# A change to a kernel

A Trainium2 kernel in Tile. Each change is traced through the code before it is run; then its result is given, and at the end why.

## The inputs

From the reference program:

~~~python
D_MODEL = 1024
BATCH = 1
SEQ = 256
DEPTH = 2
N_META = 16
BLOCK = 128
N_A_LAYERS = DEPTH // 2
N_B_LAYERS = DEPTH - N_A_LAYERS
CONV_WIDTH = 31
N_HEADS = 8
HEAD_DIM = D_MODEL // (2 * N_HEADS)
V_DIM = 2 * HEAD_DIM
ROT_DIM = HEAD_DIM // 4
ROPE_THETA = 500000.0
PEER_HEADS = 8
PEER_KEYS = 128
PEER_EXPERTS = PEER_KEYS * PEER_KEYS
PEER_HALF = 128
PEER_QDIM = 2 * PEER_HALF
PEER_TOPK = 16
PEER_CHUNK = 128
EPS = 1e-6
kernel_name = "yoco_conformer_diffattn_peer"
_drawn_inputs = setup_inputs
def setup_inputs(seed: int = 0) -> dict:
    key = jax.random.key(seed)
    ks = jax.random.split(key, 32)
    D = D_MODEL
    nrm = lambda k, shape, scale: jax.random.normal(k, shape, jnp.float32) * scale
    gain = lambda k, shape: 1.0 + 0.01 * jax.random.normal(k, shape, jnp.float32)
    return {
        "x": nrm(ks[0], (BATCH, SEQ, D), 1.0),
        "meta_tokens": nrm(ks[1], (N_META, D), 1.0),
        "a_norm_g": gain(ks[2], (N_A_LAYERS, D)),
        "a_pw1_w": nrm(ks[3], (N_A_LAYERS, D, 2 * D), D ** -0.5),
        "a_pw1_b": nrm(ks[4], (N_A_LAYERS, 2 * D), 0.01),
        "a_dw_w": nrm(ks[5], (N_A_LAYERS, CONV_WIDTH, D), CONV_WIDTH ** -0.5),
        "a_dw_b": nrm(ks[6], (N_A_LAYERS, D), 0.01),
        "a_ln_g": gain(ks[7], (N_A_LAYERS, D)),
        "a_ln_b": nrm(ks[8], (N_A_LAYERS, D), 0.01),
        "a_pw2_w": nrm(ks[9], (N_A_LAYERS, D, D), D ** -0.5),
        "a_pw2_b": nrm(ks[10], (N_A_LAYERS, D), 0.01),
        "kv_norm_g": gain(ks[11], (D,)),
        "w_kv": nrm(ks[12], (D, 2 * N_HEADS * HEAD_DIM + N_HEADS * V_DIM), D ** -0.5),
        "b_norm_g": gain(ks[13], (N_B_LAYERS, D)),
        "b_wq": nrm(ks[14], (N_B_LAYERS, D, 2 * N_HEADS * HEAD_DIM), D ** -0.5),
        "b_lambda_q1": nrm(ks[15], (N_B_LAYERS, HEAD_DIM), 0.1),
        "b_lambda_k1": nrm(ks[16], (N_B_LAYERS, HEAD_DIM), 0.1),
        "b_lambda_q2": nrm(ks[17], (N_B_LAYERS, HEAD_DIM), 0.1),
        "b_lambda_k2": nrm(ks[18], (N_B_LAYERS, HEAD_DIM), 0.1),
        "b_subln_g": gain(ks[19], (N_B_LAYERS, V_DIM)),
        "b_wo": nrm(ks[20], (N_B_LAYERS, N_HEADS * V_DIM, D), D ** -0.5),
        "f_norm_g": gain(ks[21], (DEPTH, D)),
        "f_wq": nrm(ks[22], (DEPTH, D, PEER_HEADS * PEER_QDIM), D ** -0.5),
        "f_subkey1": nrm(ks[23], (DEPTH, PEER_KEYS, PEER_HALF), PEER_HALF ** -0.5),
        "f_subkey2": nrm(ks[24], (DEPTH, PEER_KEYS, PEER_HALF), PEER_HALF ** -0.5),
        "f_u": nrm(ks[25], (DEPTH, PEER_EXPERTS, D), D ** -0.5),
        "f_v": nrm(ks[26], (DEPTH, PEER_EXPERTS, D), D ** -0.5),
        "final_norm_g": gain(ks[27], (D,)),
    }
def setup_inputs(seed=0):
    import zlib
    import numpy as np
    out = dict(_drawn_inputs(seed))
    spreads = {}
    factors = {'a_norm_g': 8.0,
     'a_pw1_b': 5.938,
     'a_dw_b': 2.875,
     'a_ln_g': 6.556,
     'a_ln_b': 6.433,
     'a_pw2_b': 3.569,
     'kv_norm_g': 8.0,
     'b_norm_g': 8.0,
     'b_lambda_k2': 4.131,
     'b_subln_g': 8.0,
     'f_norm_g': 8.0,
     'f_wq': 3.056,
     'f_subkey1': 3.121,
     'f_subkey2': 3.115,
     'f_u': 3.423,
     'f_v': 3.048,
     'final_norm_g': 6.238}
    for name, (base, spread) in spreads.items():
        noise = np.random.default_rng([zlib.crc32(name.encode()), seed]).standard_normal(out[name].shape)
        drawn = base * np.exp(spread * noise) if base else spread * noise
        out[name] = __import__('jax').numpy.asarray(drawn.astype(out[name].dtype))
    for name, factor in factors.items():
        out[name] = (out[name] * factor).astype(out[name].dtype)
    return out
~~~

## The kernel

This version passes the check below.

~~~python
import math
from contextlib import ExitStack
import numpy as np
import concourse.bass as bass
import concourse.tile as tile
from concourse import mybir
F32 = mybir.dt.float32
F32R = mybir.dt.float32r
I32 = mybir.dt.int32
U32 = mybir.dt.uint32
AF = mybir.ActivationFunctionType
ALU = mybir.AluOpType
AX = mybir.AxisListType
P = 128
D = 1024
ND = D // P
M = 16
N = 256
T = M + N
CW = 31
EPS = 1e-6
NEG = -3.0e38
LAM_INIT = 0.8 - 0.6 * math.exp(-0.3)
VECS = ["a_norm", "dw_b", "ln_g", "ln_b", "pw2_b", "kv_norm", "b_norm", "f_norm0", "f_norm1",
        "final_norm", "pw1_ba", "pw1_bg"]
VI = {n: i for i, n in enumerate(VECS)}
C_IDENT, C_IOTA, C_FOLD = 0, 128, 256
C_LOW = 272
C_MASK = C_LOW
C_ROPE = C_MASK + 128
CW_TOT = C_ROPE + 4 * T
PE_TAPS = [13] * 8
LAG = 3
GB = 8
QS = 2
S0 = 58
SE = 126
I0 = 104
def shape_consts():
    c = np.zeros((P, CW_TOT), np.float32)
    c[:, C_IDENT:C_IDENT + P] = np.eye(P, dtype=np.float32)
    c[:, C_IOTA:C_IOTA + P] = np.arange(P, dtype=np.float32)[None]
    for p in range(P):
        c[p, C_FOLD + p % M] = 1.0
    q = np.arange(P)
    c[:, C_MASK:C_MASK + P] = np.where(q[None, :] <= q[:, None], 3.0e38, NEG).astype(np.float32)
    inv = np.float32(500000.0) ** (-np.arange(0, 16, 2, dtype=np.float32) / np.float32(16))
    ang = (np.arange(T, dtype=np.float32)[:, None] * inv[None, :].astype(np.float32)).astype(np.float32)
    cos = np.cos(ang.astype(np.float64)).astype(np.float32)
    sin = np.sin(ang.astype(np.float64)).astype(np.float32)
    ct = np.ones((P, T), np.float32)
    st = np.zeros((P, T), np.float32)
    for comp in range(2):
        for half in range(2):
            b = comp * 64 + half * 8
            ct[b:b + 8] = cos.T
            st[b:b + 8] = sin.T if half else -sin.T
    c[:, C_ROPE:C_ROPE + T] = ct
    c[:, C_ROPE + T:C_ROPE + 2 * T] = st
    c[:, C_ROPE + 2 * T:C_ROPE + 3 * T] = ct * np.float32(0.125)
    c[:, C_ROPE + 3 * T:C_ROPE + 4 * T] = st * np.float32(0.125)
    return c
def build(tc, a, out_ap):
    nc = tc.nc
    V, S, PE, SY, GP = nc.vector, nc.scalar, nc.tensor, nc.sync, nc.gpsimd
    PSUM = bass.MemoryType.PSUM
    root = ExitStack()
    def pool(st, name, bufs, side="left", space=None):
        kw = dict(name=name, bufs=bufs)
        if space is not None:
            kw["space"] = space
        else:
            kw["side"] = side
        return st.enter_context(tc.tile_pool(**kw))
    cp = pool(root, "consts", 1)
    rawp = pool(root, "raw", 3)
    hlp = pool(root, "hl", 5)
    hT = cp.tile([P, ND, T], F32, name="hT")
    vec = cp.tile([P, len(VECS), ND], F32, name="vec")
    SY.dma_start(out=vec, in_=a["vecs"])
    cst = cp.tile([P, C_LOW], F32, name="cst")
    one1 = cp.tile([P, 1], F32, name="one1")
    V.memset(one1, 1.0)
    ones = one1.to_broadcast([P, P])
    ident = cst[:, C_IDENT:C_IDENT + P]
    iota = cst[:, C_IOTA:C_IOTA + P]
    fold = cst[:, C_FOLD:C_FOLD + M]
    def vcol(name, dt):
        return vec[:, VI[name], dt:dt + 1]
    def psum_pool(st, tag):
        return pool(st, "ps" + tag, 1, space=PSUM)
    class PS:
        def __init__(self, st, tag, mm=3, tr=1):
            self.p = psum_pool(st, tag)
            self.n_mm, self.n_tr = mm, tr
        def mm(self):
            return self.p.tile([P, 512], F32, name="mm", bufs=self.n_mm)
        def gg(self):
            return self.p.tile([P, 1024], F32, name="gg", bufs=2)
        def tr(self):
            return self.p.tile([P, 512], F32, name="tr", bufs=self.n_tr)
    H = ND // 2
    scrap = cp.tile([P, 1], F32, name="scrap")
    def preload(func):
        tc.keep_in_program_order(S.activation(scrap, one1, func))
    class Stream:
        def __init__(self, src, n):
            self.src, self.n, self.at, self.ready = src, n, 0, []
        def pull(self):
            raw = rawp.tile([P, ND, P], F32, name="raw")
            SY.dma_start(out=raw, in_=self.src(self.at))
            self.at += 1
            parts = []
            for k in range(2):
                hi = hlp.tile([P, H, P], F32R, name="hi")
                lo = hlp.tile([P, H, P], F32R, name="lo")
                r = raw[:, k * H:(k + 1) * H, :]
                S.activation(hi, r, AF.Copy)
                V.tensor_tensor(out=lo, in0=r, in1=hi.bitcast(F32), op=ALU.subtract)
                parts.append((hi, lo))
            self.ready.append(parts)
        def get(self):
            if not self.ready:
                self.pull()
            return self.ready.pop(0)
        def __iter__(self):
            for b in range(self.n):
                yield b, self.get()
    streams = {"pw1": Stream(lambda j: a["pw1"][j], 16), "pw2": Stream(lambda j: a["pw2"][j], 8),
               "kvq": Stream(lambda j: a["wkvq"][j], 24), "wo": Stream(lambda j: a["wo"][j], 8)}
    for layer in range(2):
        vv = a["fv"][layer].rearrange("(p i) (e c) -> p i e c", i=P, c=P)
        streams["q%d" % layer] = Stream(lambda j, l=layer: a["fwq"][l, j], 16)
        streams["u%d" % layer] = Stream(lambda j, l=layer: a["u"][l, j], P)
        streams["v%d" % layer] = Stream(lambda j, v=vv: v[:, j, :, :], P)
    SY.dma_start(out=hT[:, 0:2, :], in_=a["h0"][:, 0:2, :])
    streams["pw1"].pull()
    for d in range(2, ND, 2):
        SY.dma_start(out=hT[:, d:d + 2, :], in_=a["h0"][:, d:d + 2, :])
    SY.dma_start(out=cst, in_=a["cst"][:, 0:C_LOW])
    def mm24(out, parts, xh, xl, c0, n, halves=(0, 1)):
        for k in halves:
            hi, lo = parts[k]
            for w, x in ((hi, xh), (hi, xl), (lo, xh)):
                for j in range(H):
                    PE.matmul(out, lhsT=w[:, j, :], rhs=x[:, k * H + j, c0:c0 + n],
                              start=(k == 0 and w is hi and x is xh and j == 0),
                              stop=(k == 1 and w is lo and j == H - 1))
    def project_gen(ps, src, xh, xl, c0, ncol, cb):
        st_ = streams[src]
        for b in range(st_.at - len(st_.ready), st_.n):
            parts = st_.get()
            acc = ps.mm()
            mm24(acc[:, :ncol], parts, xh, xl, c0, ncol)
            cb(b, acc)
            yield b
    def project(*args):
        for _ in project_gen(*args):
            pass
    def rsqrt(wk, ps_ap, n, scale, tag="", then=None):
        v = wk.tile([P, n], F32, name="rs_v" + tag)
        s = wk.tile([P, n], F32, name="rs_s" + tag)
        r = wk.tile([P, n], F32, name="rs_r" + tag)
        V.tensor_scalar(out=v, in0=ps_ap, scalar1=scale, scalar2=EPS, op0=ALU.mult, op1=ALU.add)
        S.activation(s, v, AF.Sqrt)
        if then is not None:
            preload(then)
        V.reciprocal(out=r, in_=s)
        V.tensor_tensor(out=s, in0=r, in1=r, op=ALU.mult)
        V.scalar_tensor_tensor(out=s, in0=s, scalar=-0.5, in1=v, op0=ALU.mult, op1=ALU.mult)
        V.scalar_tensor_tensor(out=r, in0=s, scalar=1.5, in1=r, op0=ALU.add, op1=ALU.mult)
        return r
    def pair_squares(wk, src, n):
        out = []
        for d in range(0, ND, 2):
            s0 = wk.tile([P, n], F32, name="sqa", bufs=4)
            s1 = wk.tile([P, n], F32, name="sqb", bufs=2)
            S.activation(s0, src(d), AF.Square)
            S.activation(s1, src(d + 1), AF.Square)
            V.tensor_tensor(out=s0, in0=s0, in1=s1, op=ALU.add)
            out.append(s0)
        return out
    def tok_stat(wk, ps, sq, n, then=None):
        ch = [0, M, M + P] if n == T else [0, P]
        tp = ps.tr()
        for i, x in enumerate(sq):
            for j, c in enumerate(ch):
                PE.matmul(tp[:, j:j + 1], lhsT=x[:, c:c + P], rhs=one1, start=(i == 0 and j == 0),
                          stop=(i == len(sq) - 1), skip_group_check=True)
        return rsqrt(wk, tp[:, 0:len(ch)], len(ch), 1.0 / D, then=then)
    def spread(wk, ps, rt, n):
        ch = [(0, 0, M), (1, M, P), (2, M + P, P)] if n == T else [(0, 0, P), (1, P, P)]
        tp = ps.mm()
        for j, c, w in ch:
            PE.matmul(tp[:, c:c + w], lhsT=rt[0:w, j:j + 1].to_broadcast([w, P]), rhs=ident[0:w, 0:w],
                      start=True, stop=True)
        r = wk.tile([P, n], F32, name="rbc")
        S.activation(r, tp[:, 0:n], AF.Copy)
        return r
    def split_x(src, hi, lo):
        S.activation(hi, src, AF.Copy)
        V.tensor_tensor(out=lo, in0=src, in1=hi.bitcast(F32), op=ALU.subtract)
    def gain_split(gname, xh, xl, c0, n):
        for d in range(ND):
            S.activation(xh[:, d, :], hT[:, d, c0:c0 + n], AF.Copy, scale=vcol(gname, d))
            V.scalar_tensor_tensor(out=xl[:, d, :], in0=hT[:, d, c0:c0 + n], scalar=vcol(gname, d),
                                   in1=xh[:, d, :].bitcast(F32), op0=ALU.mult, op1=ALU.subtract)
    def rms_apply(wk, rstd, gname, xh, xl, c0, n, each=None):
        for d in range(ND):
            t = wk.tile([P, n], F32, name="xn", bufs=2)
            V.scalar_tensor_tensor(out=t, in0=hT[:, d, c0:c0 + n], scalar=vcol(gname, d), in1=rstd,
                                   op0=ALU.mult, op1=ALU.mult)
            split_x(t, xh[:, d, :], xl[:, d, :])
            if each is not None:
                each(d, t)
    def conv():
        st = ExitStack()
        ps = PS(st, "c")
        lp = pool(st, "cl", 1)
        dw = lp.tile([P, ND, CW], F32, name="dw")
        SY.dma_start(out=dw, in_=a["dw"])
        cc = lp.tile([P, ND, T], F32, name="cc")
        xh = lp.tile([P, ND, T], F32R, name="xh")
        xl = lp.tile([P, ND, T], F32R, name="xl")
        wk = pool(st, "cw", 1)
        gain_split("a_norm", xh, xl, 0, T)
        sqs = pair_squares(wk, lambda d: hT[:, d, :], T)
        stat = []
        up = pool(st, "cu", 3)
        dg = pool(st, "cd", 4)
        held = {}
        def cb(b, acc):
            i = b // 2
            if b == 0:
                stat.append(spread(wk, ps, tok_stat(wk, ps, sqs, T, then=AF.Sigmoid), T))
            rstd = stat[0]
            if b % 2 == 0:
                sg = up.tile([P, T], F32, name="sg")
                V.tensor_tensor(out=sg, in0=acc[:, :T], in1=rstd, op=ALU.mult)
                S.activation(sg, sg, AF.Sigmoid, bias=vcol("pw1_bg", i))
                held[i] = sg
                if i == ND - 1:
                    preload(AF.Sqrt)
                return
            u = up.tile([P, CW - 1 + T], F32, name="u", bufs=LAG + 2)
            V.memset(u[:, 0:CW - 1], 0.0)
            V.tensor_tensor(out=u[:, CW - 1:], in0=acc[:, :T], in1=rstd, op=ALU.mult)
            V.scalar_tensor_tensor(out=u[:, CW - 1:], in0=u[:, CW - 1:], scalar=vcol("pw1_ba", i),
                                   in1=held.pop(i), op0=ALU.add, op1=ALU.mult)
            us[i] = u
            if i >= LAG:
                tap_chain([i - LAG])
        def tap_chain(tiles):
            cps = {}
            for i in tiles:
                cps[i] = ps.gg()
                taps = PE_TAPS[i]
                for k in range(taps):
                    g = dg.tile([P, P], F32, name="dg")
                    S.activation(g, ident, AF.Copy, scale=dw[:, i, k:k + 1])
                    PE.matmul(cps[i][:, :T], lhsT=g, rhs=us[i][:, k:k + T], start=(k == 0), stop=(k == taps - 1))
            for k in range(CW):
                for i in tiles:
                    y = cc[:, i, :]
                    if k < PE_TAPS[i]:
                        continue
                    x = us[i][:, k:k + T]
                    if k == PE_TAPS[i]:
                        V.tensor_scalar(out=y, in0=x, scalar1=dw[:, i, k:k + 1], scalar2=vcol("dw_b", i),
                                        op0=ALU.mult, op1=ALU.add)
                    else:
                        V.scalar_tensor_tensor(out=y, in0=x, scalar=dw[:, i, k:k + 1], in1=y,
                                               op0=ALU.mult, op1=ALU.add)
            for i in tiles:
                V.tensor_tensor(out=cc[:, i, :], in0=cps[i][:, :T], in1=cc[:, i, :], op=ALU.add)
        us = {}
        project(ps, "pw1", xh, xl, 0, T, cb)
        for i in range(ND - LAG, ND - 2):
            tap_chain([i])
        tap_chain([ND - 2, ND - 1])
        streams["pw2"].pull()
        mean = ps.mm()
        for d in range(ND):
            PE.matmul(mean[:, :T], lhsT=ones, rhs=cc[:, d, :], start=(d == 0), stop=(d == ND - 1))
        mu = wk.tile([P, T], F32, name="mu")
        V.tensor_scalar(out=mu, in0=mean[:, :T], scalar1=1.0 / D, scalar2=None, op0=ALU.mult)
        def centred(d):
            V.tensor_tensor(out=cc[:, d, :], in0=cc[:, d, :], in1=mu, op=ALU.subtract)
            return cc[:, d, :]
        rs = spread(wk, ps, tok_stat(wk, ps, pair_squares(wk, centred, T), T, then=AF.Silu), T)
        yh = lp.tile([P, ND, T], F32R, name="yh")
        yl = lp.tile([P, ND, T], F32R, name="yl")
        for d in range(ND):
            t = wk.tile([P, T], F32, name="xn", bufs=2)
            V.tensor_tensor(out=t, in0=cc[:, d, :], in1=rs, op=ALU.mult)
            S.activation(t, t, AF.Silu, scale=vcol("ln_g", d), bias=vcol("ln_b", d))
            split_x(t, yh[:, d, :], yl[:, d, :])
        def cb2(b, acc):
            V.scalar_tensor_tensor(out=hT[:, b, :], in0=acc[:, :T], scalar=vcol("pw2_b", b),
                                   in1=hT[:, b, :], op0=ALU.add, op1=ALU.add)
        project(ps, "pw2", yh, yl, 0, T, cb2)
        streams["q0"].pull()
        st.close()
    def top16(src, vals, idx, scr):
        V.max(out=vals[:, 0:8], in_=src)
        V.max_index(out=idx[:, 0:8], in_max=vals[:, 0:8], in_values=src)
        V.match_replace(out=scr, in_to_replace=vals[:, 0:8], in_values=src, imm_value=NEG)
        V.max(out=vals[:, 8:16], in_=scr)
        V.max_index(out=idx[:, 8:16], in_max=vals[:, 8:16], in_values=scr)
    def peer(layer):
        meta = layer == 0
        ncol = T if meta else N
        c0 = T - ncol
        off = ncol - N
        gname = "f_norm%d" % layer
        st = ExitStack()
        stp = ExitStack()
        sts = ExitStack()
        ps = PS(stp, "p%d" % layer)
        act0 = pool(st, "act%d" % layer, 1).tile([P, I0, N], F32, name="act")
        if meta:
            mp = pool(st, "meta", 1, "right")
            xrep = mp.tile([P, D], F32, name="xrep")
            eidx = mp.tile([P, M], I32, name="eidx")
            mgate = mp.tile([P, M], F32, name="mgate")
            mdot = mp.tile([P, M], F32, name="mdot")
        w0 = pool(st, "w0%d" % layer, 1, "right")
        wh0 = w0.tile([P, 2, N], F32R, name="wh0")
        wl0 = w0.tile([P, 2, N], F32R, name="wl0")
        stq = ExitStack()
        qp = pool(stq, "hg%d" % layer, 1)
        gh = qp.tile([P, ND, ncol], F32R, name="gh")
        gl = qp.tile([P, ND, ncol], F32R, name="gl")
        xp = pool(sts, "xn%d" % layer, 1, "right")
        xh = xp.tile([P, ND, ncol], F32R, name="xh")
        xl = xp.tile([P, ND, ncol], F32R, name="xl")
        gp = pool(sts, "g%d" % layer, 1, "right")
        SL = gp.tile([P, 3, N], F32, name="SL")
        flat = act0.rearrange("p i t -> p (i t)")
        pos = [S0 * N]
        def shaped(ap, shape):
            if len(shape) == 1:
                return ap
            names = "abcd"[:len(shape)]
            return ap.rearrange("p (%s) -> p %s" % (" ".join(names), " ".join(names)),
                                **{n_: s_ for n_, s_ in zip(names, shape)})
        def carve(*shape):
            n = int(np.prod(shape))
            ap = flat[:, pos[0]:pos[0] + n]
            pos[0] += n
            assert pos[0] <= I0 * N
            return shaped(ap, shape)
        class Carver:
            def __init__(self):
                self.rings = {}
            def tile(self, shape, dt, name, bufs=1):
                r = self.rings.setdefault(name, [[], 0])
                if len(r[0]) < bufs:
                    r[0].append(carve(*shape[1:]))
                    return r[0][-1]
                r[1] += 1
                return r[0][(r[1] - 1) % bufs]
        wk = Carver()
        norm0 = pos[0]
        for _ in range(2):
            wk.tile([P, ncol], F32, name="xn", bufs=2)
        gain_split(gname, gh, gl, c0, ncol)
        acc0 = ps.mm()
        sqs = pair_squares(wk, lambda d: hT[:, d, c0:], ncol)
        mm24(acc0[:, :ncol], streams["q%d" % layer].get(), gh, gl, 0, ncol)
        rt = tok_stat(wk, ps, sqs, ncol)
        rstd = spread(wk, ps, rt, ncol)
        norm1 = pos[0]
        rtok = carve(2)
        xps = ps.gg() if meta else None
        def each(d, t):
            rep = wk.tile([P, 8, M], F32, name="rep", bufs=2)
            V.tensor_copy(rep, t[:, 0:M].unsqueeze(1).to_broadcast([P, 8, M]))
            PE.transpose(xps[:, d * P:(d + 1) * P], rep.rearrange("p a b -> p (a b)"), ident)
        def normalize():
            V.tensor_copy(rtok, rt[:, 1:3] if meta else rt[:, 0:2])
            rms_apply(wk, rstd, gname, xh, xl, c0, ncol, each if meta else None)
            if meta:
                S.activation(xrep[:, 0:512], xps[:, 0:512], AF.Copy)
                S.activation(xrep[:, 512:1024], xps[:, 512:1024], AF.Copy)
                rep = wk.tile([P, 8, M], F32, name="rep", bufs=2)[0:M]
                V.tensor_copy(rep, ident[0:M, 0:M].unsqueeze(1).to_broadcast([M, 8, M]))
                tp = ps.tr()
                PE.matmul(tp[:, 0:1], lhsT=rep.rearrange("p a b -> p (a b)"), rhs=rt[0:M, 0:1],
                          start=True, stop=True)
                V.tensor_copy(mrt, tp[:, 0:1])
        sk = carve(2, P)
        SY.dma_start(out=sk, in_=a["sk"][layer])
        vals = carve(2, 2, 8, M)
        idxu = carve(2, 2, 8, M).bitcast(U32)
        idxf = carve(2, 2, 8, M)
        ts = carve(2, 8, M)
        posu = carve(2, 8, M).bitcast(U32)
        if meta:
            mrt = carve(1)
            zz = carve(2, 8, P)
            GP.memset(zz, 0.0)
            mvals = carve(2, 1, M)
            midxu = carve(2, 1, M).bitcast(U32)
            midxf = carve(2, 1, M)
            mts = carve(1, M)
            mposu = carve(1, M).bitcast(U32)
        def cand_top(v1, v2, t_out, p_out):
            cand = wk.tile([P, M, M], F32, name="cand", bufs=2)
            scr = wk.tile([P, M * M], F32, name="scr2", bufs=2)
            V.tensor_tensor(out=cand, in0=v1.unsqueeze(2).to_broadcast([P, M, M]),
                            in1=v2.unsqueeze(1).to_broadcast([P, M, M]), op=ALU.add)
            top16(cand.rearrange("p a b -> p (a b)"), t_out, p_out, scr)
        tasks = []
        def cbq(b, acc):
            h, half = b // 2, b % 2
            q = wk.tile([P, ncol], F32, name="qsb", bufs=2)
            S.activation(q, acc[:, :ncol], AF.Copy)
            if meta:
                S.activation(zz[:, half, h, h * M:(h + 1) * M], acc[:, 0:M], AF.Copy)
            sc = ps.gg()
            for t in range(2):
                PE.matmul(sc[:, t * P:(t + 1) * P], lhsT=q[:, off + t * P:off + (t + 1) * P],
                          rhs=sk[:, half, :], start=True, stop=True)
            for t in range(2):
                scr = wk.tile([P, P], F32, name="scr", bufs=2)
                top16(sc[:, t * P:(t + 1) * P], vals[:, t, half, h, :], idxu[:, t, half, h, :], scr)
            if half == 1:
                for t in range(2):
                    tasks.append((2.0, lambda t=t, h=h: cand_top(vals[:, t, 0, h, :], vals[:, t, 1, h, :],
                                                                 ts[:, t, h, :], posu[:, t, h, :])))
        def resolve_half(half, nh, posu_, idxf_, ev, name):
            ns = nh * M
            if name == "d":
                assert norm1 - norm0 >= ns * M
                oh = shaped(flat[:, norm0:norm0 + ns * M], (ns, M))
            else:
                oh = wk.tile([P, ns, M], F32, name="oh" + name)
            oh4 = oh.rearrange("p (h k) r -> p h k r", h=nh)
            def first():
                ru = wk.tile([P, ns], F32, name="ru" + name, bufs=2).bitcast(U32)
                pu = posu_.rearrange("p a b -> p (a b)")
                if half == 0:
                    V.tensor_scalar(out=ru, in0=pu, scalar1=4, scalar2=None, op0=ALU.logical_shift_right)
                else:
                    V.tensor_scalar(out=ru, in0=pu, scalar1=15, scalar2=None, op0=ALU.bitwise_and)
                rf = wk.tile([P, ns], F32, name="rf" + name, bufs=2)
                V.tensor_copy(rf, ru)
                V.tensor_tensor(out=oh, in0=rf.unsqueeze(2).to_broadcast([P, ns, M]),
                                in1=iota[:, 0:M].unsqueeze(1).to_broadcast([P, ns, M]), op=ALU.is_equal)
            def second():
                V.tensor_tensor(out=oh4, in0=oh4,
                                in1=idxf_[:, half].unsqueeze(2).to_broadcast([P, nh, M, M]), op=ALU.mult)
            def third():
                V.tensor_reduce(out=ev, in_=oh, axis=AX.X, op=ALU.add)
            return [(2.5, first), (2.2, second), (2.2, third)]
        def gates(nh, ts_, dl, rt, name):
            V.tensor_tensor(out=dl, in0=ts_, in1=ts_[:, :, 0:1].to_broadcast([P, nh, M]), op=ALU.subtract)
            S.activation(dl, dl, AF.Exp, scale=rt)
            sm = wk.tile([P, nh], F32, name="sm" + name, bufs=2)
            V.tensor_reduce(out=sm, in_=dl, axis=AX.X, op=ALU.add)
            V.reciprocal(out=sm, in_=sm)
            V.tensor_tensor(out=dl, in0=dl, in1=sm.unsqueeze(2).to_broadcast([P, nh, M]), op=ALU.mult)
        def select_tasks():
            ev = carve(2, 3, 8 * M)
            dl = [ev[:, t, 2, :].rearrange("p (h k) -> p h k", h=8) for t in range(2)]
            def to_slots(t):
                tp = ps.tr()
                for i in range(3):
                    PE.transpose(tp[:, i * P:(i + 1) * P], ev[:, t, i, :], ident)
                S.activation(SL[:, :, t * P:(t + 1) * P],
                             tp[:, 0:3 * P].rearrange("p (i t) -> p i t", i=3), AF.Copy)
            r = [(0.4, lambda: V.tensor_copy(idxf, idxu))]
            for t in range(2):
                r.append((0.8, lambda t=t: gates(8, ts[:, t], dl[t], rtok[:, t:t + 1], "d")))
                for half in range(2):
                    r.extend(resolve_half(half, 8, posu[:, t], idxf[:, t], ev[:, t, half, :], "d"))
                r.append((0.1, lambda t=t: to_slots(t)))
            return r
        def meta_tasks():
            ev = carve(3, M)
            def lists(half):
                mps = ps.tr()
                for h in range(8):
                    PE.matmul(mps[:, 0:P], lhsT=zz[:, half, h, :], rhs=sk[:, half, :],
                              start=(h == 0), stop=(h == 7))
                scr = wk.tile([P, P], F32, name="scr", bufs=2)
                top16(mps[:, 0:P], mvals[:, half, 0, :], midxu[:, half, 0, :], scr)
            def cands():
                cand_top(mvals[:, 0, 0, :], mvals[:, 1, 0, :], mts[:, 0, :], mposu[:, 0, :])
                V.tensor_copy(midxf, midxu)
            def rest():
                gates(1, mts, mgate.unsqueeze(1), mrt, "m")
                for half in range(2):
                    for _, f in resolve_half(half, 1, mposu, midxf, ev[:, half, :], "m"):
                        f()
                V.scalar_tensor_tensor(out=ev[:, 2, :], in0=ev[:, 0, :], scalar=128.0, in1=ev[:, 1, :],
                                       op0=ALU.mult, op1=ALU.add)
                V.tensor_copy(eidx, ev[:, 2, :])
            return [(1.2, lambda: lists(0)), (1.2, lambda: lists(1)), (2.2, cands), (2.8, rest)]
        NB = N // GB
        due = [S0 + (i * (SE - S0)) // NB for i in range(NB)]
        acts = [act0]
        def pieces(lo, hi):
            r = []
            if lo < min(hi, I0):
                r.append((acts[0][:, lo:min(hi, I0)], lo, min(hi, I0)))
            if max(lo, I0) < hi:
                r.append((acts[1][:, max(lo, I0) - I0:hi - I0], max(lo, I0), hi))
            return r
        def gbatch(i, cur):
            t0 = i * GB
            gps = ps.gg()
            for s in range(GB // 4):
                A = gp.tile([P, 4, P], F32, name="A", bufs=2)
                B = gp.tile([P, 4, P], F32, name="B", bufs=2)
                ts0 = t0 + 4 * s
                io = iota.unsqueeze(1).to_broadcast([P, 4, P])
                V.tensor_tensor(out=A, in0=io, in1=SL[:, 0, ts0:ts0 + 4].unsqueeze(2).to_broadcast([P, 4, P]),
                                op=ALU.is_equal)
                V.tensor_tensor(out=B, in0=io, in1=SL[:, 1, ts0:ts0 + 4].unsqueeze(2).to_broadcast([P, 4, P]),
                                op=ALU.is_equal)
                for j in range(4):
                    S.activation(A[:, j, :], A[:, j, :], AF.Copy, scale=SL[:, 2, ts0 + j:ts0 + j + 1])
                for j in range(4):
                    c = (4 * s + j) * P
                    PE.matmul(gps[:, c:c + P], lhsT=A[:, j, :], rhs=B[:, j, :], start=True, stop=True)
            gv = gps.rearrange("p (t i) -> p i t", i=P)
            for ap, lo, hi in pieces(0, cur):
                sl = ap[:, :, t0:t0 + GB]
                V.tensor_tensor(out=sl, in0=gv[:, lo:hi, :], in1=sl, op=ALU.mult)
            for ap, lo, hi in pieces(cur, P):
                S.activation(ap[:, :, t0:t0 + GB], gv[:, lo:hi, :], AF.Copy)
        nxt = [0]
        credit = 0.0
        qgen = project_gen(ps, "q%d" % layer, gh, gl, 0, ncol, cbq)
        cbq(0, acc0)
        next(qgen)
        normalize()
        for _ in range(2):
            next(qgen)
        for b, parts in streams["u%d" % layer]:
            acc = ps.mm()
            mm24(acc[:, :N], parts, xh, xl, off, N)
            tau = nxt[0] * GB
            (slot, _, _), = pieces(b, b + 1)
            slot = slot[:, 0]
            if tau > 0:
                tmp = gp.tile([P, N], F32, name="ge")
                S.activation(tmp[:, 0:tau], acc[:, 0:tau], AF.Gelu)
                V.tensor_tensor(out=slot[:, 0:tau], in0=slot[:, 0:tau], in1=tmp[:, 0:tau], op=ALU.mult)
            if tau < N:
                S.activation(slot[:, tau:N], acc[:, tau:N], AF.Gelu)
            if b % QS == QS - 1 and b < 12 * QS:
                next(qgen)
                if b == 12 * QS - 1:
                    assert next(qgen, None) is None
                    stq.close()
                    acts.append(pool(st, "actb%d" % layer, 1).tile([P, P - I0, N], F32, name="actb"))
                    tasks.extend(select_tasks())
                    if meta:
                        tasks.extend(meta_tasks())
            credit = min(credit + 1.4, 3.0)
            while tasks and credit >= tasks[0][0]:
                credit -= tasks[0][0]
                tasks.pop(0)[1]()
            while nxt[0] < NB and due[nxt[0]] <= b:
                gbatch(nxt[0], b + 1)
                nxt[0] += 1
            if b == P - 2:
                streams["v%d" % layer].pull()
                split_x(acts[0][:, 0:2], wh0, wl0)
        assert nxt[0] == NB and not tasks
        sts.close()
        stp.close()
        stv = ExitStack()
        vps = pool(stv, "psv%d" % layer, 1, space=PSUM)
        banks = [vps.tile([P, 512], F32, name="o%d" % d) for d in range(ND)]
        accs = [banks[(d + 3) % ND] for d in range(ND)]
        wp = pool(stv, "w%d" % layer, 2, "right")
        if meta:
            rp = pool(stv, "rows", 3, "right")
            macc = rp.tile([P, D], F32, name="macc", bufs=1)
            urows = a["fu"]
            vrows = a["fv"][0]
        rows = {}
        def gather(k):
            r = rp.tile([P, D], F32, name="row")
            GP.indirect_dma_start(out=r, out_offset=None, in_=urows if k < M else vrows,
                                  in_offset=bass.IndirectOffsetOnAxis(ap=eidx[:, k % M:k % M + 1], axis=0))
            rows[k] = r
        def consume(k):
            r = rows.pop(k)
            if k < M:
                i = V.scalar_tensor_tensor(out=r, in0=r, scalar=1.0, in1=xrep, op0=ALU.mult, op1=ALU.mult,
                                           accum_out=mdot[:, k:k + 1])
                tc.keep_in_program_order(i)
                if k == M - 1:
                    S.activation(mdot, mdot, AF.Gelu)
                    preload(AF.Sqrt)
                    V.tensor_tensor(out=mgate, in0=mgate, in1=mdot, op=ALU.mult)
            elif k == M:
                V.tensor_scalar(out=macc, in0=r, scalar1=mgate[:, 0:1], scalar2=None, op0=ALU.mult)
            else:
                i = V.scalar_tensor_tensor(out=macc, in0=r, scalar=mgate[:, k - M:k - M + 1], in1=macc,
                                           op0=ALU.mult, op1=ALU.add)
                tc.keep_in_program_order(i)
        preload(AF.Sqrt)
        wh = wl = None
        for b, parts in streams["v%d" % layer]:
            k = b % 2
            if b == 0:
                wh, wl = wh0, wl0
            elif k == 0:
                wh = wp.tile([P, 2, N], F32R, name="wh")
                wl = wp.tile([P, 2, N], F32R, name="wl")
                (ap, _, _), = pieces(b, b + 2)
                split_x(ap, wh, wl)
            for d in range(ND):
                hi, lo = parts[d // H]
                for i, (w, x) in enumerate(((hi, wh), (hi, wl), (lo, wh))):
                    PE.matmul(accs[d][:, M:T], lhsT=w[:, d % H, :], rhs=x[:, k, :],
                              start=(b == 0 and i == 0), stop=(b == P - 1 and i == 2))
            if meta and b % 3 == 2:
                k = b // 3
                if 2 <= k < 2 * M + 2:
                    consume(k - 2)
                if k < 2 * M:
                    gather(k)
                if k == 2 * M + 3:
                    for d in range(ND):
                        PE.matmul(accs[d][:, 0:M], lhsT=macc[:, d * P:(d + 1) * P], rhs=fold,
                                  start=False, stop=False, skip_group_check=True)
        if layer == 0:
            streams["kvq"].pull()
        for d in range(ND):
            V.tensor_tensor(out=hT[:, d, c0:T], in0=accs[d][:, c0:T], in1=hT[:, d, c0:T], op=ALU.add)
        stv.close()
        st.close()
    def attention():
        st = ExitStack()
        ps = PS(st, "a", mm=2, tr=2)
        ps.gg()
        lp = pool(st, "al", 1)
        acst = lp.tile([P, CW_TOT - C_LOW], F32, name="acst")
        SY.dma_start(out=acst, in_=a["cst"][:, C_LOW:CW_TOT])
        mask = acst[:, C_MASK - C_LOW:C_MASK - C_LOW + P]
        rope = acst[:, C_ROPE - C_LOW:].rearrange("p (a t) -> p a t", a=4)
        lamv = lp.tile([64, 4], F32, name="lamv")
        SY.dma_start(out=lamv, in_=a["lam"])
        subg = lp.tile([P, 1], F32, name="subg")
        SY.dma_start(out=subg, in_=a["subg"])
        wk = pool(st, "aw", 2)
        xh = lp.tile([P, ND, T], F32R, name="kh")
        xl = lp.tile([P, ND, T], F32R, name="kl")
        bh = lp.tile([P, ND, N], F32R, name="bh")
        bl = lp.tile([P, ND, N], F32R, name="bl")
        gain_split("kv_norm", xh, xl, 0, T)
        acc0 = ps.mm()
        sqs = pair_squares(wk, lambda d: hT[:, d, :], T)
        mm24(acc0[:, :T], streams["kvq"].get(), xh, xl, 0, T)
        rtok = tok_stat(lp, ps, sqs, T)
        rstd = spread(lp, ps, rtok, T)
        for i in range(2):
            V.tensor_tensor(out=rope[:, i, :], in0=rope[:, i, :], in1=rstd, op=ALU.mult)
        for i in range(2, 4):
            V.tensor_tensor(out=rope[:, i, M:T], in0=rope[:, i, M:T], in1=rstd[:, M:T], op=ALU.mult)
        gain_split("b_norm", bh, bl, M, N)
        lpr = lp.tile([64, 2], F32, name="lpr")
        lv = lamv.rearrange("p (a b) -> p a b", b=2)
        V.tensor_tensor(out=lpr, in0=lv[:, :, 0], in1=lv[:, :, 1], op=ALU.mult)
        lps = ps.tr()
        PE.matmul(lps[:, 0:2], lhsT=one1[0:64, :].to_broadcast([64, P]), rhs=lpr, start=True, stop=True)
        lam = lp.tile([P, 2], F32, name="lamx")
        S.activation(lam, lps[:, 0:2], AF.Exp)
        V.scalar_tensor_tensor(out=lam[:, 0:1], in0=lam[:, 0:1], scalar=LAM_INIT, in1=lam[:, 1:2],
                               op0=ALU.add, op1=ALU.subtract)
        V.tensor_scalar(out=subg, in0=subg, scalar1=1.0 - LAM_INIT, scalar2=None, op0=ALU.mult)
        oh = lp.tile([P, 8, N], F32R, name="oh")
        ol = lp.tile([P, 8, N], F32R, name="ol")
        osb = lp.tile([P, 8, 2, P], F32, name="osb")
        ss = lp.tile([P, 8, 2], F32, name="ss")
        swap = list(range(8, 16)) + list(range(8)) + list(range(16, 32))
        def rotate(acc, n, ct, st_, out):
            t = wk.tile([P, n], F32, name="rt%d" % n)
            r = wk.tile([P, n], F32, name="rr%d" % n)
            V.stream_shuffle(out=t, in_=acc[:, :n], mask=swap)
            V.tensor_tensor(out=r, in0=acc[:, :n], in1=ct, op=ALU.mult)
            V.tensor_tensor(out=t, in0=t, in1=st_, op=ALU.mult)
            V.tensor_tensor(out=out, in0=r, in1=t, op=ALU.add)
        def values(acc, h):
            vt = wk.tile([P, T], F32, name="vt")
            S.activation(vt, acc[:, :T], AF.Copy)
            vc = [wk.tile([M, P], F32, name="vc0", bufs=3), wk.tile([P, P], F32, name="vc1", bufs=3),
                  wk.tile([P, P], F32, name="vc2", bufs=3)]
            tp = ps.tr()
            PE.transpose(tp[:, 0:P], vt[:, M:M + P], ident)
            PE.transpose(tp[:, P:2 * P], vt[:, M + P:T], ident)
            PE.transpose(tp[0:M, 2 * P:3 * P], vt[:, 0:M], ident)
            S.activation(vc[1], tp[:, 0:P], AF.Copy, scale=rtok[:, 1:2])
            S.activation(vc[2], tp[:, P:2 * P], AF.Copy, scale=rtok[:, 2:3])
            S.activation(vc[0], tp[0:M, 2 * P:3 * P], AF.Copy, scale=rtok[0:M, 0:1])
            return vc
        def attend(h, kT, qT):
            ats = []
            for t in range(2):
                nk = M + (t + 1) * P
                sc = ps.gg()
                e = wk.tile([P, 2, T], F32, name="e%d" % t)
                sm = wk.tile([P, 2], F32, name="sm%d" % t)
                mx = wk.tile([P, 2], F32, name="mx%d" % t)
                scv = sc.rearrange("p (c n) -> p c n", c=2)
                for c in range(2):
                    PE.matmul(scv[:, c, 0:nk], lhsT=qT[c * 64:(c + 1) * 64, t * P:(t + 1) * P],
                              rhs=kT[c * 64:(c + 1) * 64, 0:nk], start=True, stop=True)
                dg = scv[:, :, nk - P:nk]
                V.tensor_tensor(out=dg, in0=dg, in1=mask.unsqueeze(1).to_broadcast([P, 2, P]), op=ALU.min)
                V.tensor_reduce(out=mx, in_=scv[:, :, 0:nk], axis=AX.X, op=ALU.max)
                V.tensor_scalar(out=mx, in0=mx, scalar1=-1.0, scalar2=None, op0=ALU.mult)
                for c in range(2):
                    S.activation(e[:, c, 0:nk], scv[:, c, 0:nk], AF.Exp, bias=mx[:, c:c + 1],
                                 accum_out=sm[:, c:c + 1])
                V.reciprocal(out=sm, in_=sm)
                V.tensor_tensor(out=sm[:, 1:2], in0=sm[:, 1:2], in1=lam[:, 0:1], op=ALU.mult)
                V.tensor_scalar(out=e[:, 1, 0:nk], in0=e[:, 1, 0:nk], scalar1=sm[:, 1:2], scalar2=None,
                                op0=ALU.mult)
                V.scalar_tensor_tensor(out=e[:, 0, 0:nk], in0=e[:, 0, 0:nk], scalar=sm[:, 0:1],
                                       in1=e[:, 1, 0:nk], op0=ALU.mult, op1=ALU.subtract)
                tp = ps.tr()
                at = wk.tile([P, 3, P], F32, name="at%d" % t)
                for i in range(t + 1):
                    PE.transpose(tp[:, i * P:(i + 1) * P], e[:, 0, M + i * P:M + (i + 1) * P], ident)
                PE.transpose(tp[0:M, 2 * P:3 * P], e[:, 0, 0:M], ident)
                S.activation(at[:, 0:t + 1, :], tp[:, 0:(t + 1) * P].rearrange("p (i q) -> p i q", q=P), AF.Copy)
                S.activation(at[0:M, 2, :], tp[0:M, 2 * P:3 * P], AF.Copy)
                ats.append(at)
            return ats
        def mix(h, ats, vc):
            for t, at in enumerate(ats):
                po = ps.tr()
                for i in range(t + 1):
                    PE.matmul(po[:, 0:P], lhsT=at[:, i, :], rhs=vc[1 + i], start=(i == 0), stop=False)
                PE.matmul(po[:, 0:P], lhsT=at[0:M, 2, :], rhs=vc[0], start=False, stop=True)
                S.activation(osb[:, h, t, :], po[:, 0:P], AF.Copy)
                sq = wk.tile([P, P], F32, name="osq")
                S.activation(sq, po[:, 0:P], AF.Square, accum_out=ss[:, h, t:t + 1])
        def subln(h0, n):
            r = rsqrt(wk, ss[:, h0:h0 + n, :].rearrange("p a b -> p (a b)"), 2 * n, 1.0 / P, tag="o")
            for h in range(h0, h0 + n):
                tp = ps.tr()
                for t in range(2):
                    j = 2 * (h - h0) + t
                    V.tensor_scalar(out=osb[:, h, t, :], in0=osb[:, h, t, :], scalar1=r[:, j:j + 1], scalar2=None,
                                    op0=ALU.mult)
                    PE.transpose(tp[:, t * P:(t + 1) * P], osb[:, h, t, :], ident)
                S.activation(oh[:, h, :], tp[:, 0:N], AF.Copy, scale=subg)
                V.scalar_tensor_tensor(out=ol[:, h, :], in0=tp[:, 0:N], scalar=subg,
                                       in1=oh[:, h, :].bitcast(F32), op0=ALU.mult, op1=ALU.subtract)
        for b in range(24):
            h, kind = b // 3, b % 3
            if b == 0:
                acc = acc0
            else:
                parts = streams["kvq"].get()
                acc = ps.mm()
                if kind == 1:
                    mm24(acc[:, :N], parts, bh, bl, 0, N)
                else:
                    mm24(acc[:, :T], parts, xh, xl, 0, T)
            if kind == 0:
                kT = wk.tile([P, T], F32, name="kT", bufs=3)
                rotate(acc, T, rope[:, 0, :], rope[:, 1, :], kT)
            elif kind == 1:
                qT = wk.tile([P, N], F32, name="qT", bufs=3)
                rotate(acc, N, rope[:, 2, M:T], rope[:, 3, M:T], qT)
                ats = attend(h, kT, qT)
            else:
                vc = values(acc, h)
                if h == 7:
                    preload(AF.Sqrt)
                mix(h, ats, vc)
                if h == 4:
                    subln(0, 4)
        early = []
        for b in range(2):
            parts = streams["wo"].get()
            acc = ps.mm()
            mm24(acc[:, :N], parts, oh, ol, 0, N, (0,))
            early.append((acc, parts))
        subln(4, 4)
        def cbo(b, acc):
            V.tensor_tensor(out=hT[:, b, M:T], in0=acc[:, :N], in1=hT[:, b, M:T], op=ALU.add)
        for b, (acc, parts) in enumerate(early):
            mm24(acc[:, :N], parts, oh, ol, 0, N, (1,))
            cbo(b, acc)
        project(ps, "wo", oh, ol, 0, N, cbo)
        streams["q1"].pull()
        st.close()
    def final():
        st = ExitStack()
        ps = PS(st, "f")
        wk = pool(st, "fw", 1)
        res = wk.tile([P, ND, N], F32, name="res")
        rstd = spread(wk, ps, tok_stat(wk, ps, pair_squares(wk, lambda d: hT[:, d, M:], N), N), N)
        for d in range(ND):
            V.scalar_tensor_tensor(out=res[:, d, :], in0=hT[:, d, M:T], scalar=vcol("final_norm", d),
                                   in1=rstd, op0=ALU.mult, op1=ALU.mult)
            if d % 2 == 1:
                SY.dma_start(out=out_ap[:, d - 1:d + 1, :], in_=res[:, d - 1:d + 1, :])
        st.close()
    conv()
    peer(0)
    attention()
    peer(1)
    final()
    root.close()
def pack_blocks(w):
    return w.reshape(ND, P, -1, P).transpose(2, 1, 0, 3)
def pcols(v):
    return v.reshape(-1, P).T
def pack_inputs(i):
    i = {k: np.asarray(v) for k, v in i.items()}
    h0 = np.concatenate([i["meta_tokens"], i["x"][0]], axis=0).T.reshape(ND, P, T).transpose(1, 0, 2)
    b1 = i["a_pw1_b"][0]
    vecs = [i["a_norm_g"][0], i["a_dw_b"][0], i["a_ln_g"][0], i["a_ln_b"][0], i["a_pw2_b"][0],
            i["kv_norm_g"], i["b_norm_g"][0], i["f_norm_g"][0], i["f_norm_g"][1], i["final_norm_g"],
            b1[:D], b1[D:]]
    pw1 = i["a_pw1_w"][0]
    pw1 = np.stack([pw1[:, D:].reshape(D, ND, P), pw1[:, :D].reshape(D, ND, P)], axis=2).reshape(D, 2 * D)
    wkv = i["w_kv"]
    u = i["f_u"].reshape(2, P, P, ND, P).transpose(0, 2, 4, 3, 1)
    sk = np.stack([i["f_subkey1"], i["f_subkey2"]], axis=1).transpose(0, 3, 1, 2)
    r = {
        "cst": shape_consts(),
        "h0": h0,
        "vecs": np.stack([pcols(v) for v in vecs], axis=1),
        "dw": i["a_dw_w"][0].reshape(CW, ND, P).transpose(2, 1, 0),
        "pw1": pack_blocks(pw1),
        "pw2": pack_blocks(i["a_pw2_w"][0]),
        "wkvq": np.stack([pack_blocks(wkv[:, :D]), pack_blocks(i["b_wq"][0]), pack_blocks(wkv[:, D:])],
                         axis=1).reshape(3 * ND, P, ND, P),
        "wo": pack_blocks(i["b_wo"][0]),
        "fwq": np.stack([pack_blocks(i["f_wq"][l]) for l in range(2)]),
        "sk": sk,
        "u": u,
        "fu": i["f_u"][0],
        "fv": i["f_v"],
        "lam": np.stack([i["b_lambda_q1"][0], i["b_lambda_k1"][0], i["b_lambda_q2"][0],
                         i["b_lambda_k2"][0]], axis=1),
        "subg": i["b_subln_g"][0].reshape(P, 1),
    }
    return {k: np.ascontiguousarray(v) for k, v in r.items()}
def kernel(**inputs):
    import concourse.bacc as bacc
    from concourse.bass_utils import run_bass_kernel_spmd
    arrays = pack_inputs(inputs)
    nc = bacc.Bacc("TRN2", target_bir_lowering=False, num_devices=1)
    a = {n: nc.dram_tensor("in_" + n, v.shape, mybir.dt.from_np(v.dtype), kind="ExternalInput").ap()
         for n, v in arrays.items()}
    out = nc.dram_tensor("out_0_dram", (P, ND, N), F32, kind="ExternalOutput").ap()
    with tile.TileContext(nc) as tc:
        build(tc, a, out)
    r = run_bass_kernel_spmd(nc, [{"in_" + n: v for n, v in arrays.items()}], core_ids=[0])
    got = r.results[0]["out_0_dram"]
    return np.ascontiguousarray(got.transpose(2, 1, 0).reshape(1, N, D))
~~~

## The check

Each version is built for the chip and then run in the instruction-level simulator with its race detector on. The run must end, and the outputs must be finite and agree with the reference within bounds. A version can fail by a data race, a semaphore race, a deadlock, NaN or inf, wrong values, a read of memory that it has not written, or a refusal by the build. The simulator fills memory that was never written with NaN and refuses most reads of bytes that still belong to an earlier tile. Tile gives a tile its slot at its first write; tiles of one tag take their slots in the order in which the code first writes them, while other ready work may be reordered; a deadlock over slots is found when the kernel is built.

## Change 1, to the kernel above

~~~diff
--- before.py
+++ after.py
@@ -32,8 +32,8 @@
 PE_TAPS = [13] * 8
 LAG = 3
 GB = 8
-QS = 2
-S0 = 58
+QS = 3
+S0 = 61
 SE = 126
 I0 = 104
 def shape_consts():
~~~

### Trace

1. Hunks. The only hunk sets `QS` to 3 and `S0` to 61.
 - `QS` moves the `next(qgen)` calls in the u loop and the block at `b == 12 * QS - 1`.
 - `S0` moves the start of the carved scratch inside `act0` (`pos = [S0 * N]`) and the list `due`.
 - No pool, tag, semaphore or PSUM shape changes.

2. Query blocks. `acc0` takes block 0, so `project_gen` yields blocks 1..15. One `next`, then two, then twelve at b = 2, 5, ..., 35 make 15. The `assert next(qgen, None) is None` at b = 35 holds, because 35 % 3 == 2.

3. Does the scratch still fit in 43·256 = 11008 floats? Layer 0:
 - the norm area is 544+1632+9+272 = 2457, above the 2048 that `oh` "d" needs;
 - rtok 2, sk 256, vals/idxu/idxf 1536, ts/posu 512, mrt 1, zz 2048 and the meta lists 128 reach 6940;
 - qsb 544, scr 256, rep 256, cand and scr2 1024 reach 9020;
 - ev, sm, ru, rf "d" add 1296, and the meta temporaries 369, giving 10685.

 The carve assertion holds.

4. When must the scratch be dead? At b = 61 `due[0]` fires. `gbatch(0, 62)` runs `for ap, lo, hi in pieces(cur, P)` and copies gates into columns 0..7 of every slot from 62 up. Those slots include all the scratch past its first 256 floats. From then on, any task writing offset f with f % 256 in 0..7 destroys gates, and such offsets that tasks read hold gates. So the question is whether every task ends by the task loop at b = 61.

5. Credits. The early cand tasks cost 8 + 5·4 and are finished before b = 35, so credit is capped at 3.0 there. The queue then holds two cands (4.0), select (0.4 + 2·14.7 = 29.8) and meta (7.4), total 41.2. The supply through b = 61 is at most 3.0 + 26·1.4 = 39.4. At least `rest` must therefore run after `gbatch(0)`. With the earlier values the span from b = 23 to 58 gave 3.0 + 35·1.4 = 52.

6. Exact schedule, with the cap in `min(credit + 1.4, 3.0)`. In doubles 3.0 - 2.2 + 1.4 lies just below 2.2, so each such 2.2 task slips one trip.
 - b = 35 and 36 run the cands; 37 runs 0.4 and 0.8; 39 runs 2.5; 41 and 43 run 2.2 each.
 - 45, 47, 49 finish the second half, and 49 also runs `to_slots(0)`. 50 runs 0.8.
 - 51, 53, 55 and 57, 59, 61 run the halves for t = 1; 61 also runs `to_slots(1)`, leaving 0.7.

 SL is thus complete just before `gbatch(0)`, and the slot tables themselves are sound. `lists(0)` comes at 62, `lists(1)` at 63, `cands` at 64 and `rest` at 66. All four meta tasks are late.

7. What do they write over the gates? `cbq(0)` carves qsb at 6940..7211, then scr at 7212..7339 and 7340..7467. The 32 query calls precede the lists, so `lists(1)` is call 34, ring index (34-3) % 2 = 1: 7340..7467. Offset 7424 = 29·256 falls inside. Scr elements 84..91 are therefore slot 61+29 = 90, columns 0..7, already holding gates of tokens 0..7.

8. `match_replace(out=scr, ..., imm_value=NEG)` puts -3e38 wherever a top-8 key sits, and raw scores elsewhere. With 128 partitions and 8 hits in 128 keys, dozens of these cells should get -3e38. No later batch touches columns 0..7 of slot 90, and no later scr call follows.

9. At b = 90 tau exceeds 8, so `V.tensor_tensor(out=slot[:, 0:tau], in0=slot..., in1=tmp...)` multiplies by a Gelu. With normed x at gain 8 and `f_u` factor 3.423, the Gelu input has spread near 27; about half the products exceed fp32 range and become -inf. Left to run on, `split_x` would give `lo` = inf - inf = NaN, and the v matmuls would sum it into columns 16..23 of `hT`.

10. Other damage is finite: `lists(0)` at 62 reads `zz` and `sk` with gates in columns 0..7; `cands` writes sums over gates; `rest` reads `mposu[0:4]` (offset 6924, column 12) after batch 1 overwrote it. `eidx` stays in range since unmatched ranks give 0. Tile keeps these overlapping accesses in program order, so no race or deadlock follows, and `not tasks` holds at the end.

11. Weighing: the late meta tasks are certain by the exact schedule of step 6. Finite wrong values alone would follow if no -3e38 landed in a gate cell, but the traced offsets put it there. The forecast is inf/NaN in layer 0, with wrong values as the fallback.

Verdict before the run: it produces NaN or inf (chance of passing: 3 in 100).

### Result

The version produced NaN or inf.

~~~text
NonfiniteError: act_1669 has 30 nonfinite elements, 0.0457763671875%
~~~

## Trying a fix

Steps 5 to 9 found it: tasks outlive `gbatch(0)`. In act_1669, 30 elements at 0.0457763671875% make 65536, `P * 2 * N`, likely the `split_x` copy of slots 90 and 91. One repair is to finish every task before trip 61; a larger credit supply keeps `QS` and `S0`.

~~~diff
--- before.py
+++ after.py
@@ -561,5 +561,5 @@
                     if meta:
                         tasks.extend(meta_tasks())
-            credit = min(credit + 1.4, 3.0)
+            credit = min(credit + 2.0, 3.0)
             while tasks and credit >= tasks[0][0]:
                 credit -= tasks[0][0]
~~~

Recounted at 2.0 with the cap, `to_slots(0)` runs at trip 45, `to_slots(1)` at 53, `cands` at 55 and `rest` at 56 or 57. This also ends the reads of `oh` before trip 61 writes its Gelu over slot 61, where `oh` begins and where `third` ran too late. The scratch total, task order and tile counts stay. Denser use of the single `tr` tile is the small remaining risk. Chance of passing: 93 in 100.

The patched version passed the check.

The run confirms that a supply of 2.0 per trip with the cap kept at 3.0 passes; the patched version was not run on a chip. It cures the fault by ending the queue at trip 56 or 57 and keeps `QS = 3` and `S0 = 61`. It gives up the slower spreading of tasks over the trips. The order rests on tuned constants alone: the task loop could assert an empty queue before slot `S0` is written.

## Why change 1 failed

The rule, from the code: scratch carved in `act0` must be dead before its bytes become slots, so the last read of `oh` must precede the Gelu write of slot 61, and the last task `gbatch(0)`. Before the change, the queue filled at b = 23 and `rest` ran at about 54, ahead of slot 58. Ordered instructions compute the wrong data, so a chip would be harmed too (not run).

The trace in hindsight. The forecast was right. The schedule in step 6 and steps 7 to 9 decided it, and the schedule and offsets recount correctly.

Step 6 is false in "the slot tables themselves are sound". At b = 61, before the tasks, `S.activation(slot[:, tau:N], ...)` with tau = 0 overwrites slot 61, the first 256 floats of `oh`; `third` reads it afterwards, spoiling 16 index entries. Step 4 sets the deadline too late for the same reason: it asks only about the task loop at b = 61, but the first 256 floats had to be dead before that trip's Gelu write. The patched version is done before slot 61 is written.

Step 10 is false in "`mposu[0:4]` (offset 6924, column 12) after batch 1 overwrote it". Batch 1 runs at b = 63, before `cands` writes `mposu` at 64; batch 2 at 65 overwrites elements 4..11, columns 16..23.

The count in the message fits about half of 64 cells of -3e38 overflowing, but the message prints neither the cells nor their values; the NaN of `split_x` is not shown.

To carry over. When a constant moves work in a credit-paced loop whose scratch aliases a result buffer, replay the credits to the last task and compare the last use of each scratch area with the first write of results to its bytes, both by Gelu slots and by gate batches, and within one trip by their order in the code.
